# A change to a kernel

A Trainium2 kernel in raw Bass. Each change is traced through the code before it is run; then its result is given, and at the end why.

## The inputs

From the reference program:

~~~python
D_MODEL = 1024
BATCH = 1
SEQ = 512
DEPTH = 2
N_MIXERS = 2
N_FOX = (DEPTH + 1) // 2
N_MLA = DEPTH // 2
FOX_HEADS = 16
FOX_HEAD_DIM = D_MODEL // FOX_HEADS
MLA_HEADS = 16
MLA_NOPE_DIM = D_MODEL // MLA_HEADS
MLA_ROPE_DIM = MLA_NOPE_DIM // 2
MLA_V_DIM = D_MODEL // MLA_HEADS
MLA_Q_RANK = D_MODEL // 4
MLA_KV_RANK = D_MODEL // 8
D_FF = 4 * D_MODEL
Q_BLOCK = 128
ROPE_THETA = 10000.0
NORM_EPS = 1e-6
N_MOD = 6
kernel_name = "hybrid_fox_mla_adaln_trunk"
_drawn_inputs = setup_inputs
def setup_inputs(seed: int = 0) -> dict:
    key = jax.random.key(seed)
    ks = iter(jax.random.split(key, 32))
    D = D_MODEL
    def nrm(shape, fan_in, mult=1.0):
        return jax.random.normal(next(ks), shape, jnp.float32) * (mult * fan_in ** -0.5)
    def gain(shape):
        return 1.0 + 0.02 * jax.random.normal(next(ks), shape, jnp.float32)
    x = jax.random.normal(next(ks), (BATCH, SEQ, D), jnp.float32)
    c = jax.random.normal(next(ks), (BATCH, D), jnp.float32)
    offs = jax.random.randint(next(ks), (BATCH, 1), 0, 4096, dtype=jnp.int32)
    positions = (jnp.arange(SEQ, dtype=jnp.int32)[None, :] + offs).astype(jnp.int32)
    return {
        "x": x,
        "c": c,
        "positions": positions,
        "ada_w": nrm((DEPTH, D, N_MOD * D), D),
        "ada_b": 0.02 * jax.random.normal(next(ks), (DEPTH, N_MOD * D), jnp.float32),
        "norm_mix_g": gain((DEPTH, D)),
        "norm_mlp_g": gain((DEPTH, D)),
        "fox_w_in": nrm((N_FOX, D, 3 * D + FOX_HEADS), D),
        "fox_b_f": jax.random.uniform(next(ks), (N_FOX, FOX_HEADS), jnp.float32, 2.0, 6.0),
        "fox_w_out": nrm((N_FOX, D, D), D),
        "mla_w_dq": nrm((N_MLA, D, MLA_Q_RANK), D),
        "mla_q_norm_g": gain((N_MLA, MLA_Q_RANK)),
        "mla_w_uq": nrm((N_MLA, MLA_Q_RANK, MLA_HEADS * (MLA_NOPE_DIM + MLA_ROPE_DIM)), MLA_Q_RANK),
        "mla_w_dkv": nrm((N_MLA, D, MLA_KV_RANK + MLA_ROPE_DIM), D),
        "mla_kv_norm_g": gain((N_MLA, MLA_KV_RANK)),
        "mla_w_ukv": nrm((N_MLA, MLA_KV_RANK, MLA_HEADS * (MLA_NOPE_DIM + MLA_V_DIM)), MLA_KV_RANK),
        "mla_w_out": nrm((N_MLA, MLA_HEADS * MLA_V_DIM, D), MLA_HEADS * MLA_V_DIM),
        "mlp_w1": nrm((DEPTH, D, D_FF), D),
        "mlp_w2": nrm((DEPTH, D_FF, D), D_FF),
        "final_norm_g": gain((D,)),
    }
def setup_inputs(seed=0):
    import zlib
    import numpy as np
    out = dict(_drawn_inputs(seed))
    spreads = {}
    factors = {'norm_mix_g': 5.379,
     'norm_mlp_g': 2.74,
     'mla_q_norm_g': 8.0,
     'mla_kv_norm_g': 8.0,
     'final_norm_g': 2.887}
    for name, (base, spread) in spreads.items():
        noise = np.random.default_rng([zlib.crc32(name.encode()), seed]).standard_normal(out[name].shape)
        drawn = base * np.exp(spread * noise) if base else spread * noise
        out[name] = __import__('jax').numpy.asarray(drawn.astype(out[name].dtype))
    for name, factor in factors.items():
        out[name] = (out[name] * factor).astype(out[name].dtype)
    return out
~~~

## The kernel

This version passes the check below. Parts that the changes do not touch are left out, as marked.

~~~python
import math
from contextlib import ExitStack
import concourse.bass as bass
from concourse import mybir
F32 = mybir.dt.float32
F32R = mybir.dt.float32r
BF16 = mybir.dt.bfloat16
I32 = mybir.dt.int32
ALU = mybir.AluOpType
ACT = mybir.ActivationFunctionType
AXX = mybir.AxisListType.X
P = 128
T = 512
D = 1024
C = D // P
TB = T // P
HEADS = 16
# ... lines 18 to 23 left out
UW = 256
UNIT = C * UW
HALF = UNIT // 2
ADA_UNITS = 2 * 6 * D // UW
ADA_START = 8
# ... lines 29 to 57 left out
TD_MLP = (TD_FOUT + C, TD_FOUT + C + 32 + 16 + C)
TD_DKV = TD_MLP[0] + 32
TD_MOUT = TD_DKV + 16
ADA_ORDER = [(layer, w) for layer in range(2) for w in ("sc_m", "sh_m", "g_m", "sh_f", "sc_f", "g_f")]
ADA_EARLY = 16
# ... lines 63 to 71 stand in the diff
CV_GMLP = CV_GMIX + 2 * C
CV_GFIN = CV_GMLP + 2 * C
CV_GQ = CV_GFIN + C
CV_GKV = CV_GQ + 2
CV_BF = CV_GKV + 1
CV_N = CV_BF + 1
# ... lines 78 to 83 left out
def trunk(nc, xt, pos, cvec, cconst, ada, w_v, w_qk, w_f, w_fout, w_dkv, w_dq, w_mv, w_qrope, w_mqk, w_mout, w_mlp, f_dram, yt):
    ctx = ExitStack()
    with ctx:
        def sb(name, shape, dt):
            return ctx.enter_context(nc.sbuf_tensor(name, shape, dt))
        def sem(name):
            return ctx.enter_context(nc.semaphore(name))
# ... lines 91 to 97 left out
        adab = sb("adab", [P, 4, T], F32)
# ... lines 99 to 104 left out
        cv = sb("cv", [P, CV_N], F32)
        cc = sb("cc", [P, CC_N], F32)
        ones = sb("ones", [P, P], F32)
        id_b, mask_b = sb("id_b", [P, P], BF16), sb("mask_b", [P, P], BF16)
        cact = sb("cact", [P, C], F32)
        ctmp = sb("ctmp", [P, 3, C], F32)
        mod = sb("mod", [P, 2 * ADA_UNITS], F32)
        acol = sb("acol", [P, C], F32)
        adaacc = sb("adaacc", [P, 4, UW], F32)
# ... lines 114 to 116 left out
        wf_raw = sb("wf_raw", [P, C * HEADS], F32)
        wf_hi, wf_lo = (t[:, 0:C * HEADS].rearrange("p (c h) -> p c h", c=C) for t in (pt_hi, pt_lo))
        ps = [ctx.enter_context(nc.psum_tensor(f"ps{i}", [P, T], F32)) for i in range(8)]
        S_BANK = [[ps[0], ps[1]], [ps[2], ps[3]]]
        T_BANK = [ps[4], ps[5]]
        PQ, PK = ps[6], ps[7]
        ident = cc[:, CC_ID:CC_ID + P]
        sc = v_raw
        prob = [[pe_[:, 2 * r + s, :] for s in range(2)] for r in range(2)]
        cos_t, sin_t = adab[:, 0, :], adab[:, 1, :]
        ada_slots = [t.rearrange("p a t -> p (a t)") for t in (
# ... lines 128 to 133 left out
        s_cin, s_xin, s_posin, s_fin = sem("const_in"), sem("x_in"), sem("pos_in"), sem("wf_in")
        s_ast = [sem(f"ada_start_in{i}") for i in range(7)]
# ... lines 136 to 138 left out
        s_astep = [sem("ada_step_vector"), sem("ada_step_gpsimd")]
        s_adamm, s_mod, s_warm = sem("ada_mm"), sem("mod_done"), sem("table_warm")
        s_ones, s_bf, s_csil, s_cact = sem("ones_set"), sem("bf_consts"), sem("silu_act"), sem("silu_dve")
        s_tile = sem("tile_done")
        s_tact, s_tdve = sem("tile_read_act"), sem("tile_read_dve")
        s_xup, s_sq, s_acc = sem("x_updated"), sem("square_done"), sem("square_summed")
        s_ss, s_ln, s_rstd = sem("sumsq_mm"), sem("ln_done"), sem("rstd_done")
# ... lines 146 to 166 left out
        def _(sp):
            def load_w(u, src, n=UNIT, narrow=False):
                for hf in range(2):
                    split = 2 * u if narrow else 2 * u + hf - 1
                    if not (isinstance(u, int) and u == 0):
                        sp.wait_ge(s_whi, split)
                        sp.wait_ge(s_wlo, split)
                    a, b = hf * (n // 2), (hf + 1) * (n // 2)
                    sp.dma_start(w_raw[:, a:b], src[:, a:b]).then_inc(s_win[hf], 16)
            def load_ada_early(a):
                slot = ADA_SLOT[a]
# ... lines 178 to 184 stand in the diff
                    sp.wait_ge(s_astep[own], ADA_STEPS[own] * (idx - 1) + (4, 3)[own] * (hf + 1) + own * hf)
                    a0, b0 = hf * HALF, (hf + 1) * HALF
                    sp.dma_start(ada_slots[0][:, a0:b0], ada[a, :, a0:b0]).then_inc(s_ain[hf], 16)
            def operand_rows(layer, i, r):
                gp = PAIRS * layer + 2 * i + r
                sp.wait_ge(s_score, 8 * gp)
                for s in range(2):
                    if layer == 0:
                        sp.dma_start(kb[s][HD:HD + 2, :].bitcast(F32), f_dram[bass.ds(4 * i + (2 * r + s), 1), :, :]).then_inc(s_fx[s], 16)
                    else:
                        at = ROPE * (2 * r + s)
                        for dst, src in ((qa, h_hi), (qb, h_lo)):
                            sp.dma_start(dst[s][HD:MLA_K, :].bitcast(F32), src[at:at + ROPE, bass.ds(2 + i, 1), :].bitcast(F32)).then_inc(s_qx[s], 16)
                if layer == 0:
                    for s in range(2):
                        sp.wait_ge(s_qhi, 2 * gp + s + 1)
                        sp.dma_start(qb[s][0:HD, :].bitcast(F32), qa[s][0:HD, :].bitcast(F32)).then_inc(s_qx[s], 16)
                    for s in range(2):
                        sp.wait_ge(s_khi, 2 * gp + s + 1)
                        sp.dma_start(ka[s][HD:P, :].bitcast(F32), ka[s][0:HD, :].bitcast(F32)).then_inc(s_kx[s], 16)
            sp.dma_start(cv[:], cvec).then_inc(s_cin, 16)
            sp.dma_start(cc[:], cconst).then_inc(s_cin, 16)
# ... lines 207 to 215 stand in the diff
                load_ada_early(ADA_START + 2 * n + 1)
            load_w(U_QK + 1, w_qk[1])
            for part in range(2):
                sp.wait_ge(s_fr, part + 1)
                sp.dma_start(f_dram[:, part, :], f_rows[part].bitcast(F32)).then_inc(s_fdram, 16)
            sp.wait_ge(s_fdram, 32)
            operand_rows(0, 0, 0)
# ... lines 223 to 238 stand in the diff
                        load_w(U_MLP[layer] + 8 * g + n + 1, w_mlp[32 * layer + 8 * g + (n + 1)])
                    elif layer == 0:
                        load_w(U_DKV, w_dkv[0], C * 160)
                    if layer == 0 and n < 6:
                        load_ada(24 + 6 * g + n, 1, 6 + 6 * g + n)
                    if layer == 0 and last and n == 5:
                        sp.wait_ge(s_astep[1], 7 * (6 + 24))
                        sp.dma_start(adab[:, 2, :].bitcast(I32), pos.partition_broadcast(P)).then_inc(s_posin, 16)
            with sp.Fori(0, GROUPS - 1) as g:
                mlp_loads(0, g, False)
            mlp_loads(0, GROUPS - 1, True)
            load_w(U_DQ, w_dq[0], narrow=True)
            load_w(U_MV, w_mv[0], D)
            load_w(U_QROPE, w_qrope[0], 2 * T)
            load_w(U_MQK, w_mqk[0], MQK_W)
            load_w(U_MQK + 1, w_mqk[1], MQK_W)
            sp.wait_ge(s_qrd, TB)
            operand_rows(1, 0, 0)
            with sp.Fori(0, 3) as i:
                for r in range(2):
                    load_w(U_MQK + 2 * i + r + 2, w_mqk[2 * i + (r + 2)], MQK_W)
                    operand_rows(1, *after(i, r))
            load_w(U_MOUT, w_mout[0], narrow=True)
            operand_rows(1, 3, 1)
            for n in range(1, 4):
                load_w(U_MOUT + n, w_mout[n])
            load_w(U_MLP[1], w_mlp[32])
            with sp.Fori(0, GROUPS - 1) as g:
                mlp_loads(1, g, False)
            mlp_loads(1, GROUPS - 1, True)
            for c in range(C):
                sp.wait_ge(s_yn, c + 1)
                sp.dma_start(yt[:, c, :], sc[:, c, :]).then_inc(s_out[c], 16)
            for c in range(C):
                sp.wait_ge(s_out[c], 16)
        @block.gpsimd
        def _(pool):
            nc.gpsimd.memset(ones[:], 1.0).then_inc(s_ones, 1)
            for s in range(2):
                pool.wait_ge(s_ones, 1)
# ... lines 279 to 281 left out
            def waits(*pairs):
                for sem, count in pairs:
                    pool.wait_ge(sem, count)
                pool.sem_inc(s_passed, 1)
# ... lines 286 to 293 stand in the diff
                    wk = w.rearrange("p (k n) -> p k n", k=C // 2)
                    c = cact[:, hf * C // 2:(hf + 1) * C // 2].unsqueeze(2).to_broadcast([P, C // 2, UW])
                    nc.gpsimd.tensor_tensor(wk, wk, c, ALU.mult).then_inc(s_astep[1], 1)
                    waits((s_astep[1], step + 1))
                    nc.gpsimd.tensor_tensor(w[:, 0:HALF // 2], w[:, 0:HALF // 2], w[:, HALF // 2:HALF], ALU.add).then_inc(s_astep[1], 1)
                    waits((s_astep[1], step + 2))
                    out = w[:, 0:UW] if hf else acc
                    nc.gpsimd.tensor_tensor(out, w[:, 0:UW], w[:, UW:2 * UW], ALU.add).then_inc(s_astep[1], 1)
                    step = step + 3
                waits((s_astep[1], step))
                nc.gpsimd.tensor_tensor(acc, acc, w[:, 0:UW], ALU.add).then_inc(s_astep[1], 1)
            def pair_rows(layer, i, r, more, u, n):
                gp = PAIRS * layer + 2 * i + r
                def norm(st):
                    for s in range(2):
                        pr = prob[st % 2][s][:, 0:P * (st + 1)]
                        k = 2 * st + s
                        if st == 0 and s == 0:
                            before = (s_vlo, gp + 1)
                        elif st == 2 and s == 0 and more:
                            before = (s_wlo, 2 * u + 2)
                        else:
                            before = (s_norm, 8 * gp + k)
                        waits((s_rinv, 4 * gp + st + 1), before)
                        nc.gpsimd.tensor_scalar(pr, pr, rinv[:, st % 2, s:s + 1], 1.0, ALU.mult, ALU.mult).then_inc(s_norm, 1)
                waits((s_vhi, gp + 1), (s_norm, 8 * gp) if layer == 0 else (s_wlo, 2 * u))
                nc.gpsimd.tensor_tensor(vs_lo[:], v_tok[:, :, bass.ds(P * (2 * i + r), P)], vs_hi[:].bitcast(F32), ALU.subtract).then_inc(s_vlo, 1)
# ... lines 321 to 323 left out
                if more:
                    slot = r
                    for hf in range(2):
                        a, b = hf * (n // 2), (hf + 1) * (n // 2)
                        waits((s_whi, 2 * u + hf + 1), (s_wlo, 2 * u + 1) if hf else (s_norm, 8 * gp + 4) if layer == 0 else (s_vlo, gp + 1))
                        nc.gpsimd.tensor_tensor(w_lo[:, slot, a:b], w_raw[:, a:b], w_hi[:, slot, a:b].bitcast(F32), ALU.subtract).then_inc(s_wlo, 1)
# ... lines 330 to 333 left out
            pool.wait_ge(s_cact, 3)
            for a in ADA_GP:
                idx, slot = ada_own(a)[1], ADA_SLOT[a]
                uses = 16 * sum(ADA_SLOT[b] == slot for b in range(a + 1))
                ada_sum(a, idx, idx % 2, ada_slots[slot], lambda hf: (s_ast[slot], uses))
            for layer, u0, n, then in ((0, U_QK, UNIT, U_FOUT), (1, U_MQK, MQK_W, U_MOUT)):
                waits((s_astep[1], 7 * (6 + 24 * layer)))
# ... lines 341 to 345 left out
                if layer == 0:
                    waits((s_norm, 8 * PAIRS))
                    with pool.Fori(0, GROUPS) as g:
                        for k in range(6):
                            a = 24 + 6 * g + k
                            ada_sum(a, 6 + 6 * g + k, k % 2, ada_slots[0], lambda hf: (s_ain[hf], 16 * (a - ADA_EARLY + 1)))
        @block.scalar
        def _(act):
            def split_hi(u, n=UNIT, used=None):
                if used is not None:
# ... lines 356 to 362 left out
            def rstd(out, width, k):
                if k:
                    act.wait_ge(s_warm, k)
                nc.scalar.activation(warm[:], ones[:, 0:1], ACT.Ln).then_inc(s_warm, 1)
                act.wait_ge(s_ss, k + 1)
                nc.scalar.activation(out, T_BANK[1][:], ACT.Ln, bias=cc[:, CC_EPS:CC_EPS + 1], scale=1.0 / width).then_inc(s_ln, 1)
                act.wait_ge(s_ln, k + 1)
# ... lines 370 to 376 stand in the diff
                for c in range(C):
                    act.wait_ge(s_tm, C * n + c + 1)
                    nc.scalar.activation(h_hi[:, c, :], sc[:, 4 + c % 2, :], ACT.Identity, bias=sh[:, c:c + 1]).then_inc(s_hhi, 1)
            act.wait_ge(s_cin, 32)
            nc.scalar.activation(ctmp[:, 0, :], cv[:, CV_C:CV_C + C], ACT.Exp, scale=-1.0).then_inc(s_csil, 1)
            nc.scalar.activation(id_b[:], ident, ACT.Copy).then_inc(s_bf, 1)
            nc.scalar.activation(mask_b[:], cc[:, CC_MASK:CC_MASK + P], ACT.Copy).then_inc(s_bf, 1)
            act.wait_ge(s_xin, 16)
            for c in range(C):
                squares(0, c)
            act.wait_ge(s_fin, 16)
            nc.scalar.activation(wf_hi[:, :, :].rearrange("p c h -> p (c h)"), wf_raw[:], ACT.Copy).then_inc(s_wf, 1)
            split_hi(0)
            rstd(sc[:, 7, :], D, 0)
# ... lines 391 to 395 left out
            nc.scalar.activation(z, T_BANK[0][0:HEADS, :], ACT.Identity, bias=cv[0:HEADS, CV_BF:CV_BF + 1]).then_inc(s_fa, 1)
# ... lines 397 to 401 left out
            nc.scalar.activation(zl, ze, ACT.Ln, bias=ones[F_AT:F_AT + HEADS, 0:1]).then_inc(s_fa, 1)
# ... lines 403 to 423 left out
            def pt_his(gp, st):
                for s in range(2):
                    act.wait_ge(s_tr, 2 * (4 * gp + st) + s + 1)
                    nc.scalar.activation(pt(s, pt_hi, st, st + 1), T_BANK[s][:, 0:P * (st + 1)].rearrange("p (j c) -> p j c", c=P),
                                         ACT.Copy).then_inc(s_pthi, 1)
            def o_his(gp, p, banks):
                for s in range(2):
                    act.wait_ge(s_pv, 2 * gp + s + 1)
                    rows = slice(s * HD, (s + 1) * HD)
                    nc.scalar.activation(o_hi[rows, bass.ds(p, 1), :].rearrange("p a t -> p (a t)"), banks[s][rows, :], ACT.Copy).then_inc(s_ohi, 1)
            def latent_attn(p, first, more, unit):
# ... lines 435 to 439 left out
                nc.scalar.activation(vs_hi[:], v_tok[:, :, bass.ds(P * p, P)], ACT.Copy).then_inc(s_vhi, 1)
# ... lines 441 to 463 left out
            def attn(layer, i, r, more, unit):
                gp = PAIRS * layer + 2 * i + r
                act.wait_ge(s_pv, 2 * gp)
                nc.scalar.activation(vs_hi[:], v_tok[:, :, bass.ds(P * (2 * i + r), P)], ACT.Copy).then_inc(s_vhi, 1)
# ... lines 468 to 500 left out
            def mlp_group(layer, g, last, after_u):
                base = 32 * layer + 8 * g
                for k in range(8):
# ... lines 504 to 508 left out
                    if layer == 0 and last and k == 7:
                        act.wait_ge(s_trig, 8)
                        nc.scalar.activation(sin_t, adab[:, 2, :], ACT.Sin).then_inc(s_triga, 1)
                        act.wait_ge(s_trig, 12)
                        nc.scalar.activation(cos_t, adab[:, 3, :], ACT.Sin).then_inc(s_triga, 1)
                    for j in (2 * k, 2 * k + 1):
                        if k < 4:
                            act.wait_ge(s_tile, D_MLP[layer] + 16 * g + j + 1)
                            nc.scalar.activation(sc[:, j % 2, :], ps[j % RING][:], ACT.Relu).then_inc(s_tact, 1)
                            act.wait_ge(s_sqr, base + j + 1)
                            nc.scalar.activation(o_hi[:, j, :], sc[:, 2 + j % 2, :], ACT.Copy).then_inc(s_ahi, 1)
# ... lines 520 to 530 left out
            rstd(sc[:, 7, :], D, 2)
# ... lines 532 to 535 left out
            nc.scalar.activation(sc[:, 4, :], ckv_raw, ACT.Square).then_inc(s_rpa, 1)
            act.wait_ge(s_kr, 3)
            nc.scalar.activation(qa[0][0:ROPE, :], sc[0:ROPE, 1, :], ACT.Copy).then_inc(s_rpa, 1)
            rstd(sc[:, 6, :], KVR, 3)
            split_hi(U_MV, D, used=(s_tile, D_DQ))
            act.wait_ge(s_rope, 1)
            nc.scalar.activation(o_hi[:, 7, :], sc[:, 5, :], ACT.Copy).then_inc(s_rpa, 1)
# ... lines 543 to 546 left out
            for k in range(2):
                act.wait_ge(s_tdve, TD_DKV + 3 + k)
                nc.scalar.activation(adab[:, 2 + k, :], cq_raw[k], ACT.Square).then_inc(s_rpa, 1)
            rstd(adab[:, 3, :], QR, 4)
# ... lines 551 to 555 left out
            for k in range(TB):
                act.wait_ge(s_qra, 3 * k + 3)
                nc.scalar.activation(h_hi[:, 2 + k, :], adab[:, 2, :], ACT.Copy, scale=MLA_SCALE).then_inc(s_rpa, 1)
# ... lines 559 to 563 left out
        def _(dve):
            slot_of = [0]
            def split_lo(u, n=UNIT):
                for hf in range(2):
                    a, b = hf * (n // 2), (hf + 1) * (n // 2)
                    dve.wait_ge(s_whi, 2 * u + hf + 1)
                    nc.vector.tensor_tensor(w_lo[:, slot_of[0], a:b], w_raw[:, a:b], w_hi[:, slot_of[0], a:b].bitcast(F32),
                                            ALU.subtract).then_inc(s_wlo, 1)
                slot_of[0] ^= 1
# ... lines 573 to 580 stand in the diff
                    elif not early and k % 4 == 0:
                        dve.wait_ge(s_ain[k // 4], 16 * (a - ADA_EARLY + 1))
                    w = ada_slots[slot][:, k * UW:(k + 1) * UW]
                    acc = adaacc[:, par, :]
                    if k == 0:
                        nc.vector.tensor_scalar(acc, w, cact[:, 0:1], None, ALU.mult).then_inc(s_astep[0], 1)
                    else:
                        dve.wait_ge(s_astep[0], 8 * idx + k)
                        nc.vector.scalar_tensor_tensor(out=acc, in0=w, scalar=cact[:, k:k + 1], in1=acc,
                                                       op0=ALU.mult, op1=ALU.add).then_inc(s_astep[0], 1)
# ... lines 591 to 606 stand in the diff
                dve.wait_ge(s_mod, mods)
                nc.vector.scalar_tensor_tensor(out=acol[:], in0=mcols(layer, what), scalar=1.0, in1=cv[:, gain:gain + C],
                                               op0=ALU.add, op1=ALU.mult).then_inc(s_acol, 1)
            def h_chunks(n, layer, what, rk):
                sh = mcols(layer, what)
                def lo(c):
                    dve.wait_ge(s_hhi, C * n + c + 1)
                    nc.vector.scalar_tensor_tensor(out=h_lo[:, c, :], in0=sc[:, 4 + c % 2, :], scalar=sh[:, c:c + 1],
# ... lines 615 to 617 left out
                for c in range(C):
                    if c >= 2:
                        dve.wait_ge(s_hlo, C * n + c - 1)
                    nc.vector.scalar_tensor_tensor(out=sc[:, 4 + c % 2, :], in0=x[:, c, :], scalar=acol[:, c:c + 1], in1=sc[:, 7, :],
# ... lines 622 to 625 left out
            dve.wait_ge(s_csil, 1)
            nc.vector.tensor_scalar(ctmp[:, 1, :], ctmp[:, 0, :], 1.0, None, ALU.add).then_inc(s_cact, 1)
            dve.wait_ge(s_cact, 1)
            nc.vector.reciprocal(ctmp[:, 2, :], ctmp[:, 1, :]).then_inc(s_cact, 1)
# ... lines 630 to 649 stand in the diff
                for tk in range(TB):
                    dve.wait_ge(s_tile, D_V + 4 * n + tk + 1)
                    nc.vector.tensor_copy(v_tok[:, tk, n * UW:(n + 1) * UW], ps[tk][:, 0:UW]).then_inc(s_tdve, 1)
                    a = ADA_START + 2 * n
                    if tk == 0:
                        ada_early(a + 1)
                    if tk == 3:
                        ada_add(a, 2 if n < 3 else 1)
# ... lines 658 to 686 left out
            def pt_los(gp, st):
                for s in range(2):
                    dve.wait_ge(s_pthi, 2 * (4 * gp + st) + s + 1)
                    nc.vector.tensor_tensor(pt(s, pt_lo, st, st + 1), T_BANK[s][:, 0:P * (st + 1)].rearrange("p (j c) -> p j c", c=P),
                                            pt(s, pt_hi, st, st + 1).bitcast(F32), ALU.subtract).then_inc(s_ptlo, 1)
            def attn(layer, i, r, more, a):
                gp = PAIRS * layer + 2 * i + r
                maxes(gp, 0)
                maxes(gp, 1)
                rinvs(gp, 0)
                if a is not None:
# ... lines 698 to 704 stand in the diff
                rinvs(gp, 2)
                pt_los(gp, 1)
                rinvs(gp, 3)
                if more:
                    q_lo(layer, gp + 1)
# ... lines 710 to 716 stand in the diff
            def o_los(gp, p, banks):
                for s in range(2):
                    dve.wait_ge(s_ohi, 2 * gp + s + 1)
                    rows = slice(s * HD, (s + 1) * HD)
                    hi = o_hi[rows, bass.ds(p, 1), :].rearrange("p a t -> p (a t)").bitcast(F32)
                    lo = o_lo[rows, bass.ds(p, 1), :].rearrange("p a t -> p (a t)")
                    nc.vector.tensor_tensor(lo, banks[s][rows, :], hi, ALU.subtract).then_inc(s_olo, 1)
            def latent_attn(p, first, more):
# ... lines 725 to 735 left out
                if not first:
                    o_los(gp - 1, p - 1, T_BANK)
# ... lines 738 to 748 left out
            def latent_layer():
                split_lo(U_MQK + 1, MQK_W)
# ... lines 751 to 757 left out
                o_los(2 * PAIRS - 1, PAIRS - 1, T_BANK)
            def attn_layer(layer, u0, n):
# ... lines 760 to 762 left out
                a0 = ADA_START + 8 if layer == 0 else None
# ... lines 764 to 787 left out
            def mlp_group(layer, g, last, after_u):
                base = 32 * layer + 8 * g
                a = 24 + 6 * g
                for k in range(8):
# ... lines 792 to 797 left out
                    for j in (2 * k, 2 * k + 1):
                        dve.wait_ge(s_tile, D_MLP[layer] + 16 * g + j + 1) if k >= 4 else dve.wait_ge(s_tact, base + j + 1)
                        if k < 4:
                            nc.vector.tensor_tensor(sc[:, 2 + j % 2, :], sc[:, j % 2, :], sc[:, j % 2, :], ALU.mult).then_inc(s_sqr, 1)
                            dve.wait_ge(s_ahi, base + j + 1)
                            nc.vector.tensor_tensor(o_lo[:, j, :], sc[:, 2 + j % 2, :], o_hi[:, j, :].bitcast(F32), ALU.subtract).then_inc(s_alo, 1)
# ... lines 804 to 812 left out
            def trig_tables():
# ... lines 814 to 816 left out
                nc.vector.tensor_copy(k, adab[:, 2, :].bitcast(I32)).then_inc(s_trig, 1)
# ... lines 818 to 852 left out
            nc.vector.tensor_copy(ckv_raw, ps[0][:]).then_inc(s_tdve, 1)
            dve.wait_ge(s_tile, D_DKV + 2)
            nc.vector.stream_shuffle(krot, ps[1][0:ROPE, :], swap).then_inc(s_kr, 1)
            dve.wait_ge(s_triga, 2)
            nc.vector.tensor_tensor(ksum, ps[1][0:ROPE, :], cos_t[0:ROPE, :], ALU.mult).then_inc(s_tdve, 1)
# ... lines 858 to 870 left out
            nc.vector.tensor_tensor(o_lo[:, 7, :], sc[:, 5, :], o_hi[:, 7, :].bitcast(F32), ALU.subtract).then_inc(s_rope, 1)
            for k in range(2):
                dve.wait_ge(s_tile, D_DQ + 1 + k)
                nc.vector.tensor_copy(cq_raw[k], ps[2 + k][:]).then_inc(s_tdve, 1)
            def v_tile(n):
                tk, half = n // 2, n % 2
                dve.wait_ge(s_tile, D_MV + n + 1)
                nc.vector.tensor_copy(v_tok[:, tk, half * T:(half + 1) * T], ps[n % RING][:]).then_inc(s_tdve, 1)
            v_tile(0)
            dve.wait_ge(s_rpa, 9)
            nc.vector.tensor_tensor(adab[:, 2, :], adab[:, 2, :], adab[:, 3, :], ALU.add).then_inc(s_rope, 1)
# ... lines 882 to 884 left out
            for k in range(2):
                nc.vector.scalar_tensor_tensor(out=cq_n[k], in0=cq_raw[k], scalar=cv[:, CV_GQ + k:CV_GQ + k + 1], in1=adab[:, 3, :],
# ... lines 887 to 892 left out
            split_lo(U_QROPE, 2 * T)
            split_lo(U_MQK, MQK_W)
            for k in range(TB):
                a, b = adab[:, 2, :], adab[:, 3, :]
                dve.wait_ge(s_tile, D_QROPE + k + 1)
                nc.vector.stream_shuffle(b, ps[k][:], swap).then_inc(s_qra, 1)
                if k:
                    dve.wait_ge(s_qrd, k)
                nc.vector.tensor_tensor(a, ps[k][:], cos_t, ALU.mult).then_inc(s_tdve, 1)
# ... lines 902 to 913 left out
            for c in range(C):
                nc.vector.scalar_tensor_tensor(out=sc[:, c, :], in0=x[:, c, :], scalar=cv[:, CV_GFIN + c:CV_GFIN + c + 1], in1=prob[0][0],
                                               op0=ALU.mult, op1=ALU.mult).then_inc(s_yn, 1)
        @block.tensor
        def _(pe):
# ... lines 919 to 921 left out
                return nc.tensor.matmul(out, lhs[0], rhs[1], start=False, stop=stop)
            def w_view(slot, kc, n):
                return [w[:, slot, 0:kc * n].rearrange("p (k n) -> p k n", k=kc) for w in (w_hi, w_lo)]
            def w_ready(u):
# ... lines 926 to 950 stand in the diff
                def part(tk, k):
                    return product(ps[tk][:, 0:UW], [h[:, k, tk * P:(tk + 1) * P] for h in (h_hi, h_lo)],
                                   [v[:, k, :] for v in w], k == 0, k == C - 1)
                if n == 0:
                    for k in range(C):
                        pe.wait_ge(s_hlo, k + 1)
                        for tk in range(TB):
                            mm = part(tk, k)
                            if k == C - 1:
                                mm.then_inc(s_tile, 1)
                for tk in range(TB):
                    if n:
                        pe.wait_ge(s_tdve, 4 * n + tk - RING + 1)
                        for k in range(C):
                            mm = part(tk, k)
                        mm.then_inc(s_tile, 1)
                    if tk == 2:
                        ada_early(ADA_START + 2 * n, 0)
                        if n < 3:
                            ada_early(ADA_START + 2 * n + 1, 2)
            pe.wait_ge(s_wf, 2)
            for k in range(C):
                mm = product(T_BANK[0][0:HEADS, :], [w[:, k, :] for w in (wf_hi, wf_lo)], [h[:, k, :] for h in (h_hi, h_lo)],
                             k == 0, k == C - 1)
            mm.then_inc(s_fmm, 1)
            def q_part(layer, slot, k0, k1):
                if layer == 0:
                    w, n, at = w_view(slot, C, UW), C, 0
                else:
                    w, n, at = w_view(slot, 3, P), 2, 0
                for k in range(k0, min(k1, n)):
                    mm = product(PQ[:], [v[:, k, at:at + P] for v in w], [h[:, k, :] for h in (h_hi, h_lo)], k == 0, k == n - 1)
                    if k == n - 1:
                        mm.then_inc(s_pq, 1)
            def k_part(layer, slot, k0, k1):
                if layer == 0:
                    for k in range(k0, k1):
                        mm = product(PK[:], [v[:, k, P:2 * P] for v in w_view(slot, C, UW)], [h[:, k, :] for h in (h_hi, h_lo)],
                                     k == 0, k == C - 1)
                        if k == C - 1:
                            mm.then_inc(s_pk, 1)
                elif k0 == 0:
                    product(PK[:], [v[:, 2, :] for v in w_view(slot, 3, P)], [o[:, 7, :] for o in (o_hi, o_lo)],
# ... lines 994 to 1021 left out
            def transposes(gp, st, latent=False):
                for s in range(2):
# ... lines 1024 to 1029 left out
                    for j in range(st + 1):
                        mm = nc.tensor.transpose(T_BANK[s][:, P * j:P * (j + 1)], prob[st % 2][s][:, P * j:P * (j + 1)], ident)
                    mm.then_inc(s_tr, 1)
            def attend(gp, banks=S_BANK[1]):
                pe.wait_ge(s_vlo, gp + 1)
                for s in range(2):
                    pe.wait_ge(s_ptlo, 2 * (4 * gp + 3) + s + 1)
                    for j in range(TB):
                        at = s * PTH + (PTS + P) * j
                        mm = product(banks[s][:, P * j:T], [v[:, j, :] for v in (vs_hi, vs_lo)],
                                     [b[:, at:at + T - P * j] for b in (pt_hi, pt_lo)], j == 0, j == TB - 1)
                    mm.then_inc(s_pv, 1)
            def attn(layer, i, r, more, u, a):
                gp = PAIRS * layer + 2 * i + r
                slot = (r + 1) % 2
                if more:
                    w_ready(u)
                    pe.wait_ge(s_qlo, 2 * gp + 2)
# ... lines 1048 to 1054 stand in the diff
                scores(layer, gp, 2)
                scores(layer, gp, 3)
                transposes(gp, 0)
                if more:
                    if a is not None:
                        pe.wait_ge(s_mod, a)
                    pe.wait_ge(s_klo, 2 * gp + 2)
                    k_part(layer, slot, 0, 2)
                transposes(gp, 1)
                if more:
                    k_part(layer, slot, 2, 4)
                transposes(gp, 2)
                if more:
                    k_part(layer, slot, 4, 6)
                transposes(gp, 3)
                if more:
                    k_part(layer, slot, 6, 8)
                attend(gp)
            def latent_attn(p, par, first, more, u):
# ... lines 1074 to 1076 left out
                if not first:
                    attend(gp - 1, T_BANK)
# ... lines 1079 to 1081 left out
                if more:
                    w_ready(u)
                    q_part(1, (par + 1) % 2, 0, 2)
                transposes(gp, 1)
                if more:
                    k_part(1, (par + 1) % 2, 0, 2)
                transposes(gp, 2)
                transposes(gp, 3)
            def latent_layer():
# ... lines 1091 to 1100 left out
                attend(2 * PAIRS - 1, T_BANK)
            def attn_layer(layer, u0):
                w_ready(u0)
                q_part(layer, 0, 0, 8)
                if layer == 0:
                    pe.wait_ge(s_mod, ADA_START + 7)
# ... lines 1107 to 1113 left out
                a0 = ADA_START + 8 if layer == 0 else None
                with pe.Fori(0, 3) as i:
                    for r in range(2):
                        attn(layer, i, r, True, u0 + 2 * i + r + 1, None if a0 is None else a0 + 2 * i + r)
# ... lines 1118 to 1124 stand in the diff
                mm.then_inc(s_tile, 1)
            def dense_pair(banks, w, rhs, ready, widths=(P, P)):
                for k in range(C):
                    if ready(k) is not None:
                        pe.wait_ge(*ready(k))
                    for t, m in enumerate(widths):
                        mm = product(banks[t][0:m, :], [v[:, k, t * P:t * P + m] for v in w], [b[:, k, :] for b in rhs], k == 0, k == C - 1)
                        if k == C - 1:
                            mm.then_inc(s_tile, 1)
            def out_proj(layer, u0, td):
                for n in range(4):
                    w_ready(u0 + n)
                    if n == 0:
                        olo = HEADS * (layer + 1)
                        dense_pair(ps[0:2], w_view(0, C, UW), (o_hi, o_lo),
                                   lambda k: (s_olo, olo - 2) if k == 0 else (s_olo, olo) if k == C - 1 else None)
                        continue
                    for t in range(2):
                        c = 2 * n + t
# ... lines 1144 to 1151 stand in the diff
                def bank_free(j):
                    if j < 4:
                        pe.wait_ge(s_tdve, TD_MLP[layer] + 8 * g + j - 3)
                    elif j < 12:
# ... lines 1156 to 1158 left out
                for n in range(8):
                    w_ready(U_MLP[layer] + 8 * g + n)
                    rhs = (h_hi, h_lo) if n < 4 else (o_hi, o_lo)
                    if (n == 0 and first) or n == 4:
# ... lines 1163 to 1165 left out
                        dense_pair(ps[0:2], w_view(0, C, UW), rhs, lambda k: (sem_, count + k))
                    for t in range(2):
                        j = 2 * n + t
                        if not ((n == 0 and first) or n == 4):
                            bank_free(j)
                            dense_tile(ps[j % RING], w_view(n % 2, C, UW), t * P, rhs)
                        if layer == 0 and 0 < n < 7 and t == 0:
                            ada_mm(24 + 6 * g + n - 1, 1, 5 + 6 * g + n, (n + 1) % 2)
            def mlp(layer):
# ... lines 1175 to 1182 stand in the diff
            w = w_view(0, C, KVR + ROPE)
            w_ready(U_DKV)
            pe.wait_ge(s_tdve, TD_DKV - 2)
            dense_pair(ps[0:2], w, (h_hi, h_lo), lambda k: (s_hlo, 2 * C + 1 + k), (KVR, ROPE))
            w_ready(U_DQ)
            for t in range(2):
                pe.wait_ge(s_tdve, TD_DKV - 1 + t)
# ... lines 1190 to 1196 stand in the diff
                tk, half = n // 2, n % 2
                pe.wait_ge(s_tdve, TD_DKV + n + 1)
                product(ps[n % RING][:], [o[:, 7, tk * P:(tk + 1) * P] for o in (o_hi, o_lo)],
# ... lines 1200 to 1206 stand in the diff
                pe.wait_ge(s_tdve, TD_DKV + t + 9)
                for k in range(2):
                    mm = product(ps[t][:], [v[:, k, t * P:(t + 1) * P] for v in w_view(1, 2, T)], [h[:, k, :] for h in (h_hi, h_lo)],
                                 k == 0, k == 1)
                mm.then_inc(s_tile, 1)
# ... lines 1212 to 1221 left out
def kernel(**inputs):
# ... lines 1223 to 1227 left out
    which = ("sh_m", "sc_m", "g_m", "sh_f", "sc_f", "g_f")
    spans = [(layer, which.index(w) * D) for layer, w in ADA_ORDER]
    ada = cat([units(a["ada_w"][layer][:, at:at + D], UW) for layer, at in spans])
# ... lines 1231 to 1251 left out
    for layer in range(2):
# ... lines 1253 to 1255 left out
    feeds = dict(
# ... lines 1257 to 1259 left out
        w_v=units(v, UW), w_qk=w_qk, w_f=units(f, HEADS)[0],
# ... lines 1261 to 1277 left out
~~~

## The check

Each version is built for the chip and then run in the instruction-level simulator with its race detector on. The run must end, and the outputs must be finite and agree with the reference within bounds. A version can fail by a data race, a semaphore race, a deadlock, NaN or inf, wrong values, a read of memory that it has not written, or a refusal by the build. The simulator fills memory that was never written with NaN and refuses most reads of bytes that still belong to an earlier tile.

## Change 1, to the kernel above

~~~diff
--- before.py
+++ after.py
@@ -63,9 +63,17 @@
 ADA_GP = (1, 4, 8, 10, 12, 14)
 ADA_STEPS = (8, 7)
 ADA_SLOT = (0, 1, 2, 3, 4, 5, 6, 0, 3, 4, 5, 6, 0, 3, 4, 5)
+ADA_PE = (2, 6)
+ADA_MM = (0, 2, 1, 3, 6, 4, 5, 7, *range(8, ADA_EARLY))
 def ada_own(a):
-    own = int(a in ADA_GP)
-    return own, sum((b in ADA_GP) == bool(own) for b in range(a))
+    def owner(b):
+        return 1 if b in ADA_GP else 2 if b in ADA_PE else 0
+    return owner(a), sum(owner(b) == owner(a) for b in range(a))
+def ada_acc_free(a):
+    own, idx = ada_own(a)
+    if idx < 2:
+        return None
+    return ADA_MM.index(next(b for b in range(a) if ada_own(b) == (own, idx - 2))) + 1
 CV_C = 0
 CV_ADAB = CV_C + C
 CV_GMIX = CV_ADAB + 2 * ADA_UNITS
@@ -178,7 +186,10 @@
                 before = [b for b in range(a) if ADA_SLOT[b] == slot]
                 if before:
                     own, idx = ada_own(before[-1])
-                    sp.wait_ge(s_astep[own], ADA_STEPS[own] * (idx + 1))
+                    if own == 2:
+                        sp.wait_ge(s_adamm, ADA_MM.index(before[-1]) + 1)
+                    else:
+                        sp.wait_ge(s_astep[own], ADA_STEPS[own] * (idx + 1))
                 sp.dma_start(ada_slots[slot], ada[a, :, :]).then_inc(s_ast[slot], 16)
             def load_ada(a, own, idx):
                 for hf in range(2):
@@ -207,9 +218,10 @@
             for a in range(ADA_START):
                 if a == 4:
                     sp.dma_start(x[:, :, :], xt).then_inc(s_xin, 16)
+                if a == ADA_START - 1:
+                    load_w(0, w_v[0])
+                    sp.dma_start(wf_raw[:], w_f).then_inc(s_fin, 16)
                 load_ada_early(a)
-            sp.dma_start(wf_raw[:], w_f).then_inc(s_fin, 16)
-            load_w(0, w_v[0])
             for n in range(4):
                 load_w(U_V + n + 1, w_v[n + 1] if n < 3 else w_qk[0])
                 load_ada_early(ADA_START + 2 * n)
@@ -223,16 +235,16 @@
             with sp.Fori(0, 3) as i:
                 for r in range(2):
                     load_w(U_QK + 2 * i + r + 2, w_qk[2 * i + (r + 2)])
-                    load_ada(ADA_EARLY + 2 * i + r, 0, 10 + 2 * i + r)
+                    load_ada(ADA_EARLY + 2 * i + r, 0, 8 + 2 * i + r)
                     operand_rows(0, *after(i, r))
             load_w(U_FOUT, w_fout[0])
-            load_ada(22, 0, 16)
+            load_ada(22, 0, 14)
             operand_rows(0, 3, 1)
-            load_ada(23, 0, 17)
+            load_ada(23, 0, 15)
             for n in range(1, 4):
                 load_w(U_FOUT + n, w_fout[n])
             load_w(U_MLP[0], w_mlp[0])
-            sp.wait_ge(s_astep[0], 8 * 18)
+            sp.wait_ge(s_astep[0], 8 * 16)
             def mlp_loads(layer, g, last):
                 for n in range(8):
                     if not (last and n == 7):
@@ -286,8 +298,9 @@
             def ada_sum(a, idx, par, buf, arrived):
                 acc = adaacc[:, 2 + par, :]
                 step = 7 * idx
-                if not (isinstance(idx, int) and idx < 2):
-                    waits((s_adamm, a - 1))
+                free = ada_acc_free(a) if isinstance(a, int) else a - 1
+                if free is not None:
+                    waits((s_adamm, free))
                 for hf in range(2):
                     waits(arrived(hf), (s_astep[1], step))
                     w = buf[:, hf * HALF:(hf + 1) * HALF]
@@ -370,7 +383,7 @@
                 nc.scalar.activation(out, out, ACT.Exp, scale=-0.5).then_inc(s_rstd, 1)
             def squares(n, c):
                 if c >= 2:
-                    act.wait_ge(s_acc, 7 * n + max(1, c - 2))
+                    act.wait_ge(s_acc, 6 * n + max(1, c - 2))
                 nc.scalar.activation(sc[:, 4 + c % 2, :], x[:, c, :], ACT.Square).then_inc(s_sq, 1)
             def h_chunks(n, layer, what):
                 sh = mcols(layer, what)
@@ -573,8 +586,9 @@
             def ada_sum(a, idx, par, k0=0, k1=C):
                 early = isinstance(a, int) and a < ADA_EARLY
                 slot = ADA_SLOT[a] if early else 0
-                if k0 == 0 and not (isinstance(idx, int) and idx < 2):
-                    dve.wait_ge(s_adamm, a - 1)
+                free = ada_acc_free(a) if early else a - 1
+                if k0 == 0 and free is not None:
+                    dve.wait_ge(s_adamm, free)
                 for k in range(k0, k1):
                     if early and k == 0:
                         dve.wait_ge(s_ast[slot], 16 * sum(ADA_SLOT[b] == slot for b in range(a + 1)))
@@ -591,16 +605,16 @@
             def ada_early(a):
                 idx = ada_own(a)[1]
                 ada_sum(a, idx, idx % 2)
-            def ada_add(a, n=1):
+            def ada_add(a, n=1, bank=ps[7]):
                 dve.wait_ge(s_adamm, a + n)
-                nc.vector.tensor_tensor(mod[:, bass.ds(2 * a, 2 * n)], ps[7][:, 0:2 * n], cv[:, bass.ds(CV_ADAB + 2 * a, 2 * n)],
+                nc.vector.tensor_tensor(mod[:, bass.ds(2 * a, 2 * n)], bank[:, 0:2 * n], cv[:, bass.ds(CV_ADAB + 2 * a, 2 * n)],
                                         ALU.add).then_inc(s_mod, n)
             def sum_square(n, c):
-                if c == 0:
+                if c in (0, C - 1):
                     return
                 dve.wait_ge(s_sq, C * n + c + 1)
                 if c > 1:
-                    dve.wait_ge(s_acc, 7 * n + c - 1)
+                    dve.wait_ge(s_acc, 6 * n + c - 1)
                 a = sc[:, 4, :] if c == 1 else sc[:, 6, :]
                 nc.vector.tensor_tensor(sc[:, 6, :], a, sc[:, 4 + c % 2, :], ALU.add).then_inc(s_acc, 1)
             def gain_col(n, gain, layer, what, mods):
@@ -630,20 +644,19 @@
             dve.wait_ge(s_cact, 2)
             nc.vector.tensor_tensor(cact[:], ctmp[:, 2, :], cv[:, CV_C:CV_C + C], ALU.mult).then_inc(s_cact, 1)
             dve.wait_ge(s_cact, 3)
-            for a in (0, 2, 3):
+            for a in (0, 3):
                 ada_early(a)
             for c in range(C):
                 sum_square(0, c)
             ada_early(5)
             ada_add(0, 4)
             gain_col(0, CV_GMIX, 0, "sc_m", 4)
-            ada_early(6)
+            split_lo(0)
             ada_early(7)
             dve.wait_ge(s_wf, 1)
             nc.vector.tensor_tensor(wf_lo[:, :, :].rearrange("p c h -> p (c h)"), wf_raw[:],
                                     wf_hi[:, :, :].rearrange("p c h -> p (c h)").bitcast(F32), ALU.subtract).then_inc(s_wf, 1)
-            ada_add(4, 4)
-            split_lo(0)
+            ada_add(4, 4, ps[6])
             h_chunks(0, 0, "sh_m", 0)
             for n in range(4):
                 split_lo(n + 1)
@@ -698,7 +711,7 @@
                     ada_add(a - 1)
                 rinvs(gp, 1)
                 if a is not None:
-                    ada_sum(a, a - 6, r, 0, 4)
+                    ada_sum(a, a - 8, r, 0, 4)
                 maxes(gp, 2)
                 maxes(gp, 3)
                 pt_los(gp, 0)
@@ -710,7 +723,7 @@
                 pt_los(gp, 2)
                 pt_los(gp, 3)
                 if a is not None:
-                    ada_sum(a, a - 6, r, 4, 8)
+                    ada_sum(a, a - 8, r, 4, 8)
                 if more:
                     k_lo(layer, gp + 1)
                 o_los(gp, 2 * i + r, S_BANK[1])
@@ -926,25 +939,40 @@
                 pe.wait_ge(s_wlo, 2 * u + 2)
             def bank_free(first, n, td):
                 pe.wait_ge(s_tdve, td + n - 3)
-            def ada_mm(a, own, idx, par, col=0):
+            def ada_mm(a, own, idx, par, col=0, bank=ps[7]):
                 pe.wait_ge(s_astep[own], ADA_STEPS[own] * (idx + 1))
-                if col == 0 and not (isinstance(a, int) and a == 0):
+                if col == 0 and not (isinstance(a, int) and a < ADA_START):
                     pe.wait_ge(s_mod, a)
                 for j in range(2):
-                    mm = nc.tensor.matmul(ps[7][:, col + j:col + j + 1], adaacc[:, 2 * own + par, j * P:(j + 1) * P], ones[:, 0:1],
+                    mm = nc.tensor.matmul(bank[:, col + j:col + j + 1], adaacc[:, 2 * own + par, j * P:(j + 1) * P], ones[:, 0:1],
                                           start=True, stop=True)
                 mm.then_inc(s_adamm, 1)
-            def ada_early(a, col):
+            def ada_early(a, col, bank=ps[7]):
                 own, idx = ada_own(a)
-                ada_mm(a, own, idx, idx % 2, col)
-            def sum_over_features(src):
+                ada_mm(a, own, idx, idx % 2, col, bank)
+            def column_sums(src):
                 nc.tensor.matmul(T_BANK[1][:], ones[:], src, start=True, stop=True).then_inc(s_ss, 1)
+            def sum_over_features(n):
+                pe.wait_ge(s_acc, 6 * (n + 1))
+                nc.tensor.matmul(T_BANK[1][:], ones[:], sc[:, 6, :], start=True, stop=False)
+                pe.wait_ge(s_sq, C * (n + 1))
+                nc.tensor.matmul(T_BANK[1][:], ones[:], sc[:, 5, :], start=False, stop=True).then_inc(s_ss, 1)
             pe.wait_ge(s_ones, 1)
-            for a in range(ADA_START):
-                ada_early(a, 2 * (a % 4))
+            for a in ADA_MM[:ADA_START]:
+                col, bank = 2 * (a % 4), ps[7 - a // 4]
+                if a in ADA_PE:
+                    slot = ADA_SLOT[a]
+                    pe.wait_ge(s_cact, 3)
+                    pe.wait_ge(s_ast[slot], 16)
+                    for j in range(2):
+                        for k in range(C):
+                            mm = nc.tensor.matmul(bank[:, col + j:col + j + 1], ada_slots[slot][:, k * UW + j * P:k * UW + (j + 1) * P],
+                                                  cact[:, k:k + 1], start=k == 0, stop=k == C - 1)
+                    mm.then_inc(s_adamm, 1)
+                else:
+                    ada_early(a, col, bank)
                 if a == 3:
-                    pe.wait_ge(s_acc, 7)
-                    sum_over_features(sc[:, 6, :])
+                    sum_over_features(0)
             for n in range(4):
                 w = w_view(n % 2, C, UW)
                 w_ready(U_V + n)
@@ -1048,7 +1076,7 @@
                     q_part(layer, slot, 0, 4)
                 scores(layer, gp, 0)
                 if a is not None:
-                    ada_mm(a - 1, 0, a - 7, (r + 1) % 2)
+                    ada_mm(a - 1, 0, a - 9, (r + 1) % 2)
                 scores(layer, gp, 1)
                 if more:
                     q_part(layer, slot, 4, 8)
@@ -1118,7 +1146,7 @@
                 attn(layer, 3, 0, True, u0 + 7, None if a0 is None else a0 + 6)
                 attn(layer, 3, 1, False, None, None if a0 is None else a0 + 7)
                 if layer == 0:
-                    ada_mm(a0 + 7, 0, 17, 1)
+                    ada_mm(a0 + 7, 0, 15, 1)
             def dense_tile(bank, w, at, rhs):
                 for k in range(C):
                     mm = product(bank[:], [v[:, k, at:at + P] for v in w], [t[:, k, :] for t in rhs], k == 0, k == C - 1)
@@ -1144,8 +1172,7 @@
                         if c >= RING:
                             pe.wait_ge(s_tdve, td + c - 3)
                         dense_tile(ps[c % RING], w_view(n % 2, C, UW), t * P, (o_hi, o_lo))
-                pe.wait_ge(s_acc, 7 * (2 * layer + 2))
-                sum_over_features(sc[:, 6, :])
+                sum_over_features(2 * layer + 1)
             def mlp_group(layer, g, first):
                 base = 32 * layer + 8 * g
                 norm = 2 * layer + 1
@@ -1175,8 +1202,7 @@
                 mlp_group(layer, 0, True)
                 with pe.Fori(1, GROUPS) as g:
                     mlp_group(layer, g, False)
-                pe.wait_ge(s_acc, 7 * (2 * layer + 3))
-                sum_over_features(sc[:, 6, :])
+                sum_over_features(2 * layer + 2)
             attn_layer(0, U_QK)
             out_proj(0, U_FOUT, TD_FOUT)
             mlp(0)
@@ -1190,7 +1216,7 @@
                 dense_tile(ps[2 + t], w_view(1, C, UW), t * P, (h_hi, h_lo))
                 if t == 0:
                     pe.wait_ge(s_rpa, 1)
-                    sum_over_features(sc[:, 4, :])
+                    column_sums(sc[:, 4, :])
             w_ready(U_MV)
             pe.wait_ge(s_rope, 2)
             for n in range(2 * TB):
@@ -1200,7 +1226,7 @@
                         [v[:, 0, half * T:(half + 1) * T] for v in w_view(0, 1, D)], True, True).then_inc(s_tile, 1)
                 if n == 3:
                     pe.wait_ge(s_rope, 3)
-                    sum_over_features(adab[:, 2, :])
+                    column_sums(adab[:, 2, :])
             w_ready(U_QROPE)
             pe.wait_ge(s_rope, 7)
             for t in range(TB):
~~~

### Trace

1. Hunks in order.
- Constants: `ADA_PE = (2, 6)`, `ADA_MM` (PE order of the early units), a third owner in `ada_own`, and `ada_acc_free`.
- SP `load_ada_early`: slot reuse after an owner-2 unit waits `s_adamm`.
- SP prologue: `load_w(0)` and `wf_raw` move ahead of the load of unit 7.
- SP attention loads: DVE idx falls by 2; the closing wait is 8*16.
- gpsimd `ada_sum`: new wait count on `s_adamm`.
- ACT `squares`: 7n becomes 6n.
- DVE: `ada_sum` wait, a `bank` argument in `ada_add`, `sum_square` skips c=7, the prologue is reordered, and `a - 8` replaces `a - 6`.
- PE: `ada_mm` bank, `sum_over_features` as two matmuls on `T_BANK[1]`, units 2 and 6 multiplied directly, units 4..7 in ps[6], idx shifts, and `column_sums`.

2. Owners. gpsimd has 1,4,8,10,12,14 (idx 0..5). PE has 2,6. DVE has 0,3,5,7,9,11,13,15 (idx 0..7). Unit 16 is then DVE idx 8, which is `a - 8` and `8 + 2*i + r`; 22 and 23 are 14 and 15. The `ada_mm(a - 1, 0, a - 9, (r + 1) % 2)` call for a=16 is unit 15, idx 7, parity 1, which agrees. The last call uses idx 15, parity 1, and SP's 8*16 covers all sixteen.

3. Can an accumulator row be overwritten before PE has read it? `ada_acc_free` on DVE gives: 5→1 (unit 0), 7→4 (unit 3), 9→7 (unit 5 is at ADA_MM index 6), 11→8, 13→10, 15→12. On gpsimd: 8→3 (unit 1 at index 2), 10→6 (unit 4 at index 5), 12→9, 14→11. Each is the position of the previous user of that parity, plus one. Unit 16 waits 15 and needs 14 (unit 13); 17 waits 16 and needs 16; 18 waits 17 and needs 17. Units 22 and 23 are ints but not `early`, so they take `a - 1`. The rows stay protected. The gpsimd `waits` calls, which also increment `s_passed`, keep their number: idx 0 and 1 skip one, as before.

4. Slot reuse. Slot 0 for unit 7 waits `s_astep[0]` 8. Unit 8 waits 16 (unit 3, idx 1). Unit 9 waits `s_astep[1]` 14, 10 waits `s_astep[0]` 24, and 11 waits `s_adamm` 5, which is unit 6 at index 4. Unit 12 waits 32, 13 waits gpsimd 21, 14 waits 40, and 15 waits gpsimd 28. PE's `pe.wait_ge(s_ast[slot], 16)` for slot 6 precedes that `s_adamm` 5, so the second arrival on `s_ast[6]` cannot meet it.

5. A suspicion: unit 16 is loaded into slot 0, last used by gpsimd's unit 12, while SP waits only on DVE's idx 7 (unit 15). Formerly unit 15 waited `s_adamm` 14, which covered unit 12; now it waits 12, and unit 12 is count 13. Is the load still ordered? DVE starts unit 15 only after `dve.wait_ge(s_tile, D_V + 4 * n + tk + 1)` at n=3, tk=0. PE issues that tile after n=2's `ada_early(ADA_START + 2 * n, 0)`, which waited for gpsimd's unit 12 to finish. The Trainium skill's tensor engine page says matmuls start and complete in program order. The order survives through the tile semaphore, and SP's wait for q from PE covers it again.

6. The PE units. For unit 2 (ps7, col 4) and unit 6 (ps6, col 4), j is outer and k inner, with `start=k == 0`, so no other start falls inside a group. By the skill's PSUM page a start clears the bits of the whole bank but not the data; finished columns keep their values. The result for column jP+m is the sum over p and k of w times cact, as adaacc followed by ones gives. Operands: a slot is filled by a plain SP DMA and cact is F32, with `s_cact` 3 and `s_ast` waited. A moving width of 1 is what `ones[:, 0:1]` already has. The slot list itself is left out.

7. Banks. The first four in `ADA_MM` are 0,2,1,3, all in ps7, so `ada_add(0, 4)` at `s_adamm` 4 reads complete columns. PE then writes ps[6] for 6,4,5,7 while DVE reads ps7: different banks. `ada_add(4, 4, ps[6])` waits 8. Unit 8 goes back to ps7 after `s_mod` 8, past both adds. ps6 is PQ; `q_part` comes after V tiles that need `s_hlo`, which DVE raises after that add.

8. The norm. `sum_square` increments for c=1..6, six per norm. Squares c=2 waits 1, c=3 waits 1, c=4 waits 2, c=7 waits 5: the reader of sc[5] at c=5 is done. sc[6] then holds chunks 0..6 and sc[5] holds chunk 7; PE waits 6(n+1) and 8(n+1). The two matmuls are adjacent in ps5, start then accumulate, with one `s_ss`. The indices 2*layer+1 and 2*layer+2 equal the old 7*(2*layer+2) and 7*(2*layer+3) groups. The rewrite of sc[4], sc[5] by `h_chunks` comes after rstd, hence after `s_ss`. Left-out users of `s_acc`, if any, cannot be checked.

9. Deadlock in the prologue? SP sends 0..6, w_v, wf and then 7 after unit 0. DVE does 0, 3, the sums, 5 (`s_adamm` 1), add at 4, then `split_lo(0)`. That needs ACT's `split_hi(0)`, which needs squares, wf and w_raw, none waiting on DVE beyond `s_acc`. DVE's unit 7 now follows the split, and nothing in the split needs unit 7. PE: 0,2,1,3, norm, 6,4,5,7; 5 and 7 come from DVE without needing later PE work (7 needs count 4). The chain ends.

10. `split_lo(0)` moving ahead of unit 7 and of the add of units 4..7 writes w_lo; `wf_lo` keeps its place after unit 7. Slots 3..6 are still used in the V loop, which itself uses w_lo, and slots 1 and 2 are finished at `s_adamm` 4. The shift columns in mod reach ACT through `s_tm` raised by later DVE instructions; the add still precedes `h_chunks` in the same queue. Lines 615 to 617, which may hold a wait, are left out.

11. Weighing: no fault follows from the printed lines. The riskiest new access is SP's overwrite of slot 0 by unit 16 against gpsimd's unit 12, closed by the n=3 tile wait after PE's `ada_early(12)`. The PE read of slot 6 is closed by `s_adamm` 5. Remaining doubt lies in the left-out slot list and `h_chunks` lines. The version is expected to pass.

Verdict before the run: it passes the check (chance of passing: 86 in 100).

### Result

The version failed with a data race.

~~~text
RaceCondition: Single-core race (core 0)
READ(ones) without proper synchronization with prior op WRITE(ones) which is Pool instruction #5, but this READ is only synchronized with Pool instructions through #4.
Prior Instruction I-1175 :  PL Memset out=[dt.float32@ones_set:[[128, 128], [1, 128]]] mode=Const constant=1065353216  update:S[ones_set]++1
Current Instruction I-1991 : ACT Activation out=[dt.float32@warm_set:[[1, 128], [1, 1]]] in=[dt.float32@ones_set:[[128, 128], [1, 1]], 0, 1, 0] func=ActivationFunctionType.Ln  update:S[table_warm]++1
~~~

## Trying a fix

The message sets ScalarE's read of `ones[:, 0:1]` in `rstd` (the `Ln` into `warm`) against the `memset(ones[:], 1.0)`, Pool instruction #5; ScalarE is ordered only behind Pool #4. With k = 0, `rstd` skips `s_warm` and never waits `s_ones`. Before the change unit 3 was DVE idx 2, so `ada_sum` waited `s_adamm` 2. PE raises that after its own `s_ones` wait. DVE's square sums came next, and `squares` waits their `s_acc`, so ScalarE inherited the order. With `ADA_PE = (2, 6)` DVE's units 0 and 3 are idx 0 and 1, `ada_acc_free` gives None, and the chain is gone. A repair that keeps this read must order ScalarE after the memset. Waiting at the first reader does that directly; restoring DVE's wait would undo the new schedule. The printed later `ones` bias follows in the same queue, and PE already waits `s_ones`.

~~~diff
--- before.py
+++ after.py
@@ -377,4 +377,6 @@
                 if k:
                     act.wait_ge(s_warm, k)
+                else:
+                    act.wait_ge(s_ones, 1)
                 nc.scalar.activation(warm[:], ones[:, 0:1], ACT.Ln).then_inc(s_warm, 1)
                 act.wait_ge(s_ss, k + 1)
~~~

The first `rstd` now waits for the memset's own increment, so the read is ordered. Later `rstd` calls follow it in ScalarE's queue. Pool performs the memset before any printed wait, so no deadlock cycle arises, and no count changes. The remaining risk is a second order that the dropped `s_adamm` wait also supplied, or a fault in the left-out slot list or `s_acc` users that the early stop hid. A pass is likely. Chance of passing: 84 in 100.

The patched version passed the check.

The run confirms the cause: with `s_ones` waited before the first `Ln`, the race is gone and no second fault shows; the patched version was not run on a chip. The patch cures the fault, keeps the new unit owners and gives up only ScalarE's freedom to start that `Ln` before the memset. "Restoring DVE's wait would undo the new schedule" overstates: it would put back one wait, while the owners stay. A wait at the head of ScalarE's program would also order the read.

## Why change 1 failed

The deciding rule is in the Trainium skill's architecture page: engines run in parallel and synchronise only through semaphores. What protected the read of `ones` before was the wait for a free accumulator row, which served another purpose.

On a chip the order is truly missing. The printed code only writes `warm`, and the later printed read of `ones`, the bias of `zl`, follows `s_ss`. So a stale value would likely spoil only scratch (not run).

The trace in hindsight. Step 3 went wrong by omission. Its "The rows stay protected." answered only whether an accumulator row could be overwritten. It passed over unit 3 itself, whose old wait on `s_adamm` vanished, and what else hung on that wait was never asked.

Step 9 noted that the split needs nothing from DVE "beyond `s_acc`", but used this only against deadlock. No step visited the read of `ones[:, 0:1]` in `rstd`. The printed prologue of ACT shows no wait on `s_ones`; following `s_acc` back through DVE's `for a in (0, 3):` would have shown the break.

The counts in steps 3, 4, 5 and 8 recount correctly. Step 11's riskiest access, the slot 0 overwrite, was not the one that failed, and the patched version passed with it unchanged. Its statement that "no fault follows from the printed lines" was false: the lost wait and the unguarded read are both printed.

To carry over. When a change drops a wait because its own buffer no longer needs it, or moves work off an engine, trace which other reads were ordered only through that wait, such as a constant set once by another engine and read early with no wait of its own.
